# A change to a kernel

A Trainium2 kernel in raw Bass. Each change is traced through the code before it is run; then its result is given, and at the end why.

## The inputs

From the reference program:

~~~python
D_MODEL = 1024
BATCH = 1
SEQ = 128
DEPTH = 2
DEC_BATCH = 1
DEC_SEQ = 256
PAST_LEN = 128
GRID_W = 64
A_HEADS = 4
A_DH = 64
A_DV = 128
B_HEADS = 8
B_DH = 64
NA_ROWS = 8
NA_COLS = 16
C_HEADS = 4
C_DK = 64
C_DV = 128
RET_CHUNK = 128
N_BRANCH = 3
N_EXPERTS = 16
EXPERT_FF = 1024
EC_FACTOR = 2
ROPE_BASE = 10000.0
EPS = 1e-6
Q_BLOCK = 128
NEG_INF = -1e30
A_QK = A_HEADS * 2 * A_DH
A_V = A_HEADS * A_DV
B_W = B_HEADS * B_DH
C_QK = C_HEADS * C_DK
C_V = C_HEADS * C_DV
D_IN = 2 * A_QK + A_V + 3 * B_W + 2 * C_QK + 2 * C_V + N_BRANCH * D_MODEL
kernel_name = 'hybrid_diffusion_trunk_step'
~~~

The reference program's inputs, by name, type and shape:

~~~text
x_prompt: float32 [1, 128, 1024]
x_sample: float32 [1, 256, 1024]
cache_a_k: float32 [1, 2, 128, 4, 2, 64]
cache_a_v: float32 [1, 2, 128, 4, 128]
cache_b_k: float32 [1, 2, 128, 8, 64]
cache_b_v: float32 [1, 2, 128, 8, 64]
state_c_fwd: float32 [1, 2, 4, 64, 128]
state_c_bwd: float32 [1, 2, 4, 64, 128]
c: float32 [1, 1024]
c_ctx: float32 [1024]
w_mod: float32 [2, 1024, 6144]
b_mod: float32 [2, 6144]
norm_mix: float32 [2, 1024]
norm_ffn: float32 [2, 1024]
w_in: float32 [2, 1024, 7680]
diff_lambda: float32 [2, 4, 64]
diff_norm: float32 [2, 512]
na_rpb: float32 [2, 8, 15, 31]
ret_decay: float32 [2, 2, 4]
ret_norm: float32 [2, 512]
w_proj_a: float32 [2, 512, 1024]
w_proj_b: float32 [2, 512, 1024]
w_proj_c: float32 [2, 512, 1024]
w_out: float32 [2, 1024, 1024]
w_router: float32 [2, 1024, 16]
w_exp_gate: float32 [2, 16, 1024, 1024]
w_exp_up: float32 [2, 16, 1024, 1024]
w_exp_down: float32 [2, 16, 1024, 1024]
norm_final: float32 [1024]
~~~

## The kernel

This version passes the check below. Parts that the changes do not touch are left out, as marked.

~~~python
import math
from contextlib import ExitStack
import numpy as np
import concourse.bass as bass
from concourse import mybir
F32 = mybir.dt.float32
ALU = mybir.AluOpType
ACT = mybir.ActivationFunctionType
AX_X = mybir.AxisListType.X
P = 128
D = 1024
KD = D // P
NBLK = 3
T = NBLK * P
CTX = slice(0, P)
LAT = slice(P, T)
DEPTH = 2
GRID_W = 64
HEADS_A = 4
HEADS_B = 8
HEADS_C = 4
RPB_ROWS, RPB_COLS = 15, 31
NE = 16
CAP_CTX = 2 * P // NE
CAP_LAT = 2 * (T - P) // NE
SLOTS = CAP_CTX + CAP_LAT
HALF = P // 2
EPS = 1e-6
SCALE = 64 ** -0.5
NEG = -1e30
SLAB = 512
RING = 4
DENSE_SLABS = 32
EXPERT_SLABS = 6
MOD_AHEAD = 4
DVE_MODULATES = ((0, 2, 3, 5, 6), (2, 4, 7))
CONST_AT = {}
# ... lines 38 to 44 left out
CONST_COLS = _at
def shape_constants():
    t = np.zeros((P, CONST_COLS), np.float32)
    def put(name, value):
        a, b = CONST_AT[name]
        t[:, a:b] = value
# ... lines 51 to 80 left out
    put("gather_experts", np.tile(np.eye(32)[:, 0:NE], (4, 1)))
# ... lines 82 to 91 left out
def build(nc, x_rows, cvec, cache_k, cache_v, state_f, state_b, w_mod, layer_vectors, layer_scalars,
          w_in, rpb_rev, w_pa, w_pb, w_pc, w_out, w_router, w_gate, w_up, w_down, norm_final, const_in,
          y_out, new_ak, new_av, new_bk, new_bv, new_sf, new_sb):
    ctx = ExitStack()
    sems = []
    def sb(name, shape):
        return ctx.enter_context(nc.sbuf_tensor(name, shape, F32))
    def sem(name):
        s = ctx.enter_context(nc.semaphore(name))
        sems.append(s)
        return s
    with ctx:
        ring = sb("ring", [P, RING, KD, SLAB])
        xT = sb("xT", [P, KD, T])
        hT = sb("hT", [P, KD, T])
        const = sb("const", [P, CONST_COLS])
        dense = sb("dense", [P, 13824])
        silu_c = sb("silu_c", [P, KD, 32])
        modT = sb("modT", [P, 48, 2])
        scale_mix = sb("scale_mix", [P, KD, 2])
        scale_ffn = sb("scale_ffn", [P, KD, 2])
        vec_rows = sb("vec_rows", [72, P])
        vecT = sb("vecT", [P, 72])
        square = sb("square", [P, 2, T])
        rs = sb("rs", [P, T])
        tmp = sb("tmp", [P, 2, T])
        wide = sb("wide", [P, 2, KD, SLAB])
        wide_cols = wide[:].rearrange("p u k n -> p (u k n)")
        merged = wide_cols[:, 0:KD * T].rearrange("p (k t) -> p k t", k=KD)
        bias0 = wide_cols[:, KD * T:KD * T + 2048].rearrange("p (r c) -> p r c", c=GRID_W)
        probs = wide_cols[:, KD * T + 2048:KD * T + 2048 + 4 * T].rearrange("p (a b t) -> p a b t", a=2, b=2)
        probsT = wide_cols[:, KD * T + 2048 + 4 * T:KD * T + 2048 + 8 * T].rearrange("p (a b t) -> p a b t", a=2, b=2)
        assert KD * T + 2048 + 8 * T == 2 * KD * SLAB
        akcT = sb("akcT", [P, 4, P])
        bkcT = sb("bkcT", [P, 4, P])
        small = sb("small", [P, 2, 8])
        layer_rows = sb("layer_rows", [P, 4 * 64 + 8 + 2])
        lam_rows = layer_rows[:, 0:256].rearrange("p (a d) -> p a d", a=4)
        decay = layer_rows[:, 256:264]
        layer_c = layer_rows[:, 264:266]
        lamb = sb("lamb", [P, 8])
        gain_a = sb("gain_a", [P, 4])
# ... lines 134 to 143 left out
        def c_(name):
            a, b = CONST_AT[name]
            return const[:, a:b]
# ... lines 147 to 149 left out
        AQ, AK, BQ, BK, CQ, CK, CG = 0, 4, 8, 12, 16, 18, 20
# ... lines 151 to 173 left out
        def carve(n):
            nonlocal at
            at += n
            return dense[:, at - n:at]
# ... lines 178 to 194 left out
        psum = ctx.enter_context(nc.psum_tensor("psum", [P, 8, SLAB], F32))
        Z = [0, 1]
        S = [2, 3]
        TR = [4, 7]
        O = [5, 6]
        slab_in = [sem(f"slab_in{i}") for i in range(EXPERT_SLABS)]
        mod_in = [ctx.enter_context(nc.semaphore(f"mod_in{i}")) for i in range(MOD_AHEAD)]
        router_in = sem("router_in")
        rows_in = sem("rows_in")
        small_in = sem("small_in")
# ... lines 205 to 216 left out
        c_ready = sem("c_ready")
        c_zero = sem("c_zero")
        vec_tr = sem("vec_tr")
        vec_ready = sem("vec_ready")
# ... lines 221 to 321 left out
        V, A_, G, M = nc.vector, nc.scalar, nc.gpsimd, nc.tensor
        def chain(eng, s):
            n = 0
            def then(ins):
                nonlocal n
                n += 1
                ins.then_inc(s, 1)
                eng.wait_ge(s, n)
            return then
        def clear_all(used):
            with nc.Block() as block:
                @block.sync
                def _(sp):
                    for s in used[0::5]:
                        sp.sem_clear(s)
                @block.tensor
                def _(pe):
                    for s in used[1::5]:
                        pe.sem_clear(s)
                @block.vector
                def _(dve):
                    for s in used[2::5]:
                        dve.sem_clear(s)
                @block.scalar
                def _(sc):
                    for s in used[3::5]:
                        sc.sem_clear(s)
                @block.gpsimd
                def _(pool):
                    for s in used[4::5]:
                        pool.sem_clear(s)
        def mod_ahead(sp, of_layer, j):
            sp.dma_start(ring[:, j], w_mod[of_layer].rearrange("(k p) n -> p k n", p=P)[:, :, j * SLAB:(j + 1) * SLAB]
                         ).then_inc(mod_in[j], 16)
        def sum_squares(dve, first):
            dve.wait_ge(sq_ready, first + 2)
            V.tensor_tensor(sum_sq, square[:, 0, :], square[:, 1, :], ALU.add).then_inc(sq_used, 2)
            for k in range(2, KD):
                dve.wait_ge(sq_used, first + k)
                dve.wait_ge(sq_ready, first + k + 1)
                V.tensor_tensor(sum_sq, sum_sq, square[:, k % 2, :], ALU.add).then_inc(sq_used, 1)
        def transpose(out, in_):
            n = in_.shape[0]
            return M.matmul(out, in_, ident[0:n, 0:n], start=True, stop=True, is_transpose=True)
        x_in = hT[:].rearrange("p k t -> p (k t)").rearrange("p (b d) -> p b d", b=NBLK)
        with nc.Block() as block:
            @block.sync
            def _(sp):
                sp.dma_start(vec_rows[0:2 * KD, :], cvec.rearrange("g (k p) -> (g k) p", p=P)).then_inc(rows_in, 16)
                sp.dma_start(const[:], const_in).then_inc(rows_in, 16)
                sp.dma_start(x_in, x_rows.rearrange("(b p) d -> p b d", p=P)).then_inc(rows_in, 16)
                for j in range(MOD_AHEAD):
                    mod_ahead(sp, 0, j)
            @block.tensor
            def _(pe):
                pe.wait_ge(rows_in, 48)
                for k in range(KD):
                    if k >= 4:
                        pe.wait_ge(x_ev, k - 3)
                    for b in range(NBLK):
                        last = transpose(psum[:, k % 4, b * P:(b + 1) * P], x_in[:, b, k * P:(k + 1) * P])
                    last.then_inc(x_tr, 1)
                transpose(psum[:, 4, 0:2 * KD], vec_rows[0:2 * KD, :]).then_inc(vec_tr, 1)
            @block.vector
            def _(dve):
                for k in range(KD):
                    dve.wait_ge(x_tr, k + 1)
                    V.tensor_copy(xT[:, k, :], psum[:, k % 4, 0:T]).then_inc(x_ev, 1)
            @block.gpsimd
            def _(pool):
                G.memset(silu_c[:], 0.0).then_inc(c_zero, 1)
                G.memset(w_r[:], 0.0)
            @block.scalar
            def _(sc):
                sc.wait_ge(vec_tr, 1)
                sc.wait_ge(c_zero, 1)
                A_.activation(silu_c[:, :, 0:2].rearrange("p k g -> p g k"),
                              psum[:, 4, 0:2 * KD].rearrange("p (g k) -> p g k", g=2), ACT.Silu).then_inc(c_ready, 1)
        clear_all([rows_in, x_tr, x_ev, vec_tr, c_zero, c_ready])
        with nc.Fori(0, DEPTH) as layer:
            with nc.Block() as block:
                START_FILL = [("mod", 0), ("mod", 1), ("modT", 0), ("mod", 2), ("modT", 1), ("mod", 3), ("modT", 2), ("modT", 3)]
                Z_FIRST = 11
                A_FILL = [[("z", Z_FIRST + t)] for t in range(14)]
                B_FILL = ([[("norm", t), ("z", 25 + t)] for t in range(4)] + [[("z", 25 + t)] for t in range(4, 8)]
                          + [[("mod", 4), ("mod", 5)], [("modT", 4), ("mod", 6), ("modT", 5)], [("mod", 7), ("modT", 6), ("mod", 8)],
                             [("modT", 7), ("mod", 9), ("modT", 8)], [("mod", 10), ("modT", 9), ("mod", 11)], [("modT", 10), ("modT", 11)]])
                FILL = START_FILL + [("z", g) for g in range(Z_FIRST)] + [x for step in A_FILL + B_FILL for x in step]
                FILLERS = len(FILL)
                def f_of(kind, i):
                    return FILL.index((kind, i))
                def mod_rows(j):
                    if j < 4:
                        return probsT.rearrange("p a b t -> p (a b t)")[:, (j % 2) * SLAB:(j % 2 + 1) * SLAB]
                    return (square, tmp)[j % 2][:].rearrange("p u t -> p (u t)")[:, 0:SLAB]
                parts_start = probsT.rearrange("p a b t -> p (a b t)")[:, 2 * SLAB:2 * SLAB + P]
                def mod_parts(j):
                    return parts_start[:, 32 * j:32 * j + 32] if j < 4 else rs[:, 32 * (j - 4):32 * (j - 3)]
                Z_GROUPS = ([(0, j, "T") for j in range(4)] + [(1, j, "T") for j in range(4)]
                            + [(2, j, "rows") for j in range(NBLK)]
                            + [(3, j, "T") for j in range(4)] + [(4, j, "T") for j in range(4)]
                            + [(5, j, "rows") for j in range(NBLK)]
                            + [(6, j, "T") for j in range(4)] + [(7, j, "rows") for j in range(NBLK)]
                            + [(8, j, "T") for j in range(4)])
                SCATTER_ORDER = [4 * (q // 2) + 2 * half + q % 2 for q in range(4) for half in range(2)]
                UNITS = 12
                A_STEPS = UNITS + 2
                SLABS = ([("mod", j) for j in range(MOD_AHEAD)] + [("w_in", j) for j in range(9)] + [("mod", j) for j in range(4, 12)]
                         + [x for b in range(3) for x in (("w_in", 9 + 2 * b), ("branch", b), ("w_in", 10 + 2 * b))] + [("w_out", 0), ("w_out", 1)])
                assert len(SLABS) == DENSE_SLABS
                def slab_source(n):
                    kind, j = SLABS[n]
                    w = [w_pa, w_pb, w_pc][j] if kind == "branch" else {"mod": w_mod, "w_in": w_in, "w_out": w_out}[kind]
                    rows = w[layer].rearrange("(k p) n -> p k n", p=P)
                    return rows if kind == "branch" else rows[:, :, j * SLAB:(j + 1) * SLAB]
                def slab_into(n):
                    if SLABS[n][0] == "branch":
                        return ring[:, n % RING].rearrange("p k n -> p (k n)").rearrange("p (k n) -> p k n", k=4)
                    return ring[:, n % RING]
                def expert_slab(s):
                    return ring[:, s] if s < RING else wide[:, s - RING]
                def chunk_ready_wait(eng, mixer, k):
                    by_dve = DVE_MODULATES[mixer]
                    if k in by_dve:
                        eng.wait_ge(h_dve, (len(DVE_MODULATES[0]) if mixer else 0) + by_dve.index(k) + 1)
                    else:
                        eng.wait_ge(h_act, (KD - len(DVE_MODULATES[0]) if mixer else 0) + sum(c not in by_dve for c in range(k)) + 1)
                def wait_slab_free(eng, n):
                    kind, j = SLABS[n]
                    if kind == "mod":
                        eng.wait_ge(z_full, f_of("mod", j) + 1)
                    elif kind == "w_in" and j < 9:
                        last_group = max(g for g, (slab, _, _) in enumerate(Z_GROUPS) if slab == j)
# ... lines 455 to 462 left out
                def _(sp):
                    sp.dma_start(vec_rows[:], layer_vectors[layer]).then_inc(small_in, 16)
                    sp.dma_start(layer_rows[:], bass.AP(layer_scalars.tensor, layer_scalars.offset + layer * 266, [[0, P], [1, 266]])).then_inc(small_in, 16)
                    sp.dma_start(kc_rows, cache_k[layer]).then_inc(keys_in, 16)
                    for n in range(MOD_AHEAD, DENSE_SLABS):
                        wait_slab_free(sp, n - RING)
                        sp.dma_start(slab_into(n), slab_source(n)).then_inc(slab_in[n % RING], 16)
                        if n == MOD_AHEAD + 2:
                            sp.dma_start(vc_rows, cache_v[layer]).then_inc(values_in, 16)
                            sp.dma_start(w_r[:, :, 0:NE], w_router[layer].rearrange("(k p) e -> p k e", p=P)).then_inc(router_in, 16)
                            for d, src in enumerate((state_f, state_b)):
                                sp.dma_start(state0[:, d], src[layer].rearrange("(c i) k e -> (i k) c e", c=2)).then_inc(state_in, 16)
                            for b in range(2):
                                for half in range(2):
                                    q_row = 2 * b + half
                                    skew = bass.AP(rpb_rev.tensor,
                                                   rpb_rev.offset + layer * (HEADS_B * RPB_ROWS * RPB_COLS) + ((7 - q_row) * HEADS_B * RPB_COLS + 15 - (GRID_W - 1)),
                                                   [[1, GRID_W], [RPB_COLS, 4 * HEADS_B], [1, GRID_W]])
                                    sp.dma_start(bias[b][GRID_W * half:GRID_W * (half + 1)], skew).then_inc(bias_in, 16)
                    def load(expert, s):
                        w = (w_gate, w_up, w_down)[s // 2]
                        sp.dma_start(expert_slab(s), w[layer, expert].rearrange("(k p) n -> p k n", p=P)[:, :, (s % 2) * SLAB:(s % 2 + 1) * SLAB]
                                     ).then_inc(slab_in[s], 16)
                    def wait_used(expert, s):
                        sp.wait_ge((gate_h, up_h, down_full)[s // 2], expert * 2 + (s % 2 + 1))
                    for s in (0, 1, 5, 2, 3, 4):
                        if s < RING:
                            wait_slab_free(sp, DENSE_SLABS - RING + s)
                        elif s == 5:
                            sp.wait_ge(br_read, 3 * KD)
                        else:
                            sp.wait_ge(w_full, KD)
                            sp.wait_ge(stored, 32)
                        load(0, s)
                    with sp.Fori(0, NE - 1) as expert:
                        for s in range(EXPERT_SLABS):
                            wait_used(expert, s)
                            load(expert + 1, s)
                    for j in range(MOD_AHEAD):
                        wait_used(NE - 1, j)
                        mod_ahead(sp, DEPTH - 1 - layer, j)
                @block.gpsimd
                def _(pool):
                    link = chain(pool, pool_link)
                    pool.wait_ge(decay_exp, 1)
                    four = [P, 4, P]
                    link(G.tensor_tensor(in_decay[:], in_decay[:], c_("is_below").unsqueeze(1).to_broadcast(four), ALU.mult))
                    link(G.tensor_tensor(bwd_decay[:], bwd_decay[:], c_("is_above").unsqueeze(1).to_broadcast(four), ALU.mult))
                    G.tensor_tensor(in_decay[:], in_decay[:], bwd_decay[:], ALU.add).then_inc(in_decay_ready, 1)
                    pool.wait_ge(bias_in, 64)
                    for b in bias:
                        G.tensor_tensor(b, b, c_("window").unsqueeze(1).to_broadcast([P, 32, GRID_W]), ALU.add).then_inc(bias_ready, 1)
                    pool.wait_ge(cg_exp, 1)
                    G.tensor_scalar(cg_sig, cg_sig, 1.0, None, ALU.add).then_inc(cg_one, 1)
                    pool.wait_ge(br_full, 3 * KD)
                    G.memset(acc, 0.0).then_inc(acc_zero, 1)
                @block.tensor
                def _(pe):
                    def slab_here(n):
                        pe.wait_ge(slab_in[n % RING], 16 * (n // RING))
                    def bank_free(f):
                        if f >= 2:
                            pe.wait_ge(z_read, f - 1)
                        return Z[f % 2]
                    def norm_sum(bank, n):
                        pe.wait_ge(sq_used, n)
                        M.matmul(psum[:, bank, 0:T], ones, sum_sq, start=True, stop=True).then_inc(nsum, 1)
# ... lines 530 to 543 left out
                    def mod_transposed(j):
                        f = f_of("modT", j)
                        pe.wait_ge(z_read, max(f_of("mod", j) + 1, f - 1))
                        for c in range(4):
                            last = transpose(psum[:, Z[f % 2], c * P:(c + 1) * P], mod_rows(j)[:, c * P:(c + 1) * P])
                        last.then_inc(z_full, 1)
                    def z_group(g):
                        slab, j, kind = Z_GROUPS[g]
                        n = SLABS.index(("w_in", slab))
                        f = f_of("z", g)
                        if j == 0:
                            slab_here(n)
                        bank = bank_free(f)
                        cols = slice(j * P, (j + 1) * P)
                        for k in range(KD):
                            if g == 0:
                                chunk_ready_wait(pe, 0, k)
                            if kind == "T":
                                last = M.matmul(psum[:, bank, 0:T], ring[:, n % RING, k, cols], hT[:, k, :], start=k == 0, stop=k == KD - 1)
                            else:
                                last = M.matmul(psum[:, bank, :], hT[:, k, cols], ring[:, n % RING, k, :], start=k == 0, stop=k == KD - 1)
                        last.then_inc(z_full, 1)
                    def a_norm(t):
                        f = f_of("norm", t)
                        pe.wait_ge(a_sq, t + 1)
                        M.matmul(psum[:, bank_free(f), 0:T], ones, square[:, t % 2, :], start=True, stop=True).then_inc(z_full, 1)
                    def rotated(c):
                        pe.wait_ge(z_read, f_of("z", c) + 1)
                        if c == 0:
                            pe.wait_ge(rs_ready, 1)
                        if c >= 2:
                            pe.wait_ge(rope_done, c - 1)
                        M.matmul(psum[:, S[c % 2], 0:2 * P], c_("rot"), zT[:, AQ + c, LAT], start=True, stop=True).then_inc(rot_full, 1)
                    def fill(step):
                        for kind, i in step:
                            {"mod": mod_slab, "modT": mod_transposed, "z": z_group, "norm": a_norm}[kind](i)
                    fill(START_FILL[:3])
                    pe.wait_ge(small_in, 16 * 2)
                    transpose(psum[:, TR[1], 0:72], vec_rows[:, :]).then_inc(vec_tr, 1)
                    norm_sum(S[0], KD)
                    fill(START_FILL[3:])
                    for g in range(Z_FIRST):
                        z_group(g)
                        if g >= 2 and g - 2 < 8:
                            rotated(g - 2)
                    pe.wait_ge(keys_in, 16)
                    for rows, bank in ((akc_rows, O[0]), (bkc_rows, O[1])):
                        for c in range(4):
                            last = transpose(psum[:, bank, c * P:(c + 1) * P], rows[:, c * P:(c + 1) * P])
                        last.then_inc(kc_tr, 1)
                    def keys_in_rows(first, bank):
                        for c in range(4):
                            last = transpose(psum[:, bank, c * P:(c + 1) * P], zT[:, first + c, CTX])
                        last.then_inc(ko_tr, 1)
                    keys_in_rows(AK, TR[0])
                    pe.wait_ge(rope_done, 8)
                    pe.wait_ge(kc_ev, 2)
                    pe.wait_ge(values_in, 16)
# ... lines 602 to 687 left out
                    def c_att(h):
                        c, i = divmod(h, 2)
                        part = slice(64 * i, 64 * i + 64)
                        if h >= 2:
                            pe.wait_ge(att_ready, h - 1)
                        for b in range(NBLK):
                            blk = slice(b * P, (b + 1) * P)
                            last = M.matmul(psum[:, S[h % 2], blk], zT[part, CK + c, blk], zT[part, CQ + c, blk], start=True, stop=True)
                        last.then_inc(att_full, 1)
# ... lines 697 to 714 left out
                    def c_mean(h):
                        if h == 0:
                            pe.wait_ge(st_ev, 1)
                        pe.wait_ge(co_read, h + 1)
                        if h >= 1:
                            pe.wait_ge(ccen, h)
                        M.matmul(psum[:, TR[0], 0:T], ones, c_raw[:, h % 2, :], start=True, stop=True).then_inc(cmean_full, 1)
                    def c_var(h):
                        pe.wait_ge(csq, h + 1)
                        if h >= 1:
                            pe.wait_ge(crs, h)
                        M.matmul(psum[:, TR[1], 0:T], ones, square[:, h % 2, :], start=True, stop=True).then_inc(cvar_full, 1)
                    for m in range(3 * KD):
                        branch, j = divmod(m, KD)
# ... lines 729 to 800 left out
                    def gather(e, blocks):
                        for b in blocks:
                            for half in range(2):
                                last = M.matmul(psum[HALF * half:HALF * (half + 1), O[0], :], pick[:, e, b, :],
                                                h_rows[:, b, half * SLAB:(half + 1) * SLAB], start=b == 0, stop=b == NBLK - 1)
                            if b == NBLK - 1:
                                last.then_inc(xg_full, 1)
                    def gathered_transposed(expert):
                        pe.wait_ge(xg_read, expert + 1)
                        for q in range(4):
                            last = transpose(psum[:, O[1], q * P:(q + 1) * P], xg[:, q * P:(q + 1) * P])
                        last.then_inc(xt_full, 1)
                    def expert_step(pair, e, last_expert):
                        def nth(per_expert, x):
                            return pair * (2 * per_expert) + (e * per_expert + x)
                        def product(s, bank, signal, lhs):
                            before = DENSE_SLABS // RING - 1 if s < RING else 0
                            pe.wait_ge(slab_in[s], pair * (16 * 2) + 16 * (before + e + 1))
                            w = expert_slab(s)
                            for k in range(KD):
                                for half in range(2):
                                    last = M.matmul(psum[HALF * half:HALF * (half + 1), bank, (s % 2) * 256:(s % 2 + 1) * 256], lhs(k),
                                                    w[:, k, half * 256:(half + 1) * 256], start=k == 0, stop=k == KD - 1)
                            last.then_inc(signal, 1)
                        def xg_half(k):
                            return xgT[:, k % 4, k // 4, :]
# ... lines 827 to 872 left out
                def _(sc):
                    link = chain(sc, act_link)
                    def squares(first):
                        for k in range(KD):
                            if first + k >= 2:
                                sc.wait_ge(sq_used, first + k - 1)
                            if first:
                                sc.wait_ge(w_read, k + 1)
                            A_.activation(square[:, k % 2, :], xT[:, k, :], ACT.Square).then_inc(sq_ready, 1)
                    def inverse_rms(bank, n):
                        sc.wait_ge(nsum, n)
                        link(A_.activation(rs[:], psum[:, bank, 0:T], ACT.Ln, scale=1.0 / D, bias=c_("eps")))
                        A_.activation(rs[:], rs[:], ACT.Exp, scale=-0.5).then_inc(rs_ready, 1)
                    def modulate(mixer, scale, shift):
                        for k in range(KD):
                            if k not in DVE_MODULATES[mixer]:
                                sc.wait_ge(norm_mul, mixer * KD + k + 1)
                                for g, cols in enumerate((CTX, LAT)):
                                    last = A_.activation(hT[:, k, cols], hT[:, k, cols], ACT.Identity,
                                                         bias=modT[:, shift + k, g:g + 1], scale=scale[:, k, g:g + 1])
                                last.then_inc(h_act, 1)
                    A_.preload_act_table_set("natural_log_exp_and_others")
                    squares(0)
                    def read_mod(j):
                        f = f_of("mod", j)
                        sc.wait_ge(z_full, f + 1)
                        if j == 4:
                            sc.wait_ge(a_done, 4)
                        A_.activation(mod_rows(j), psum[:, Z[f % 2], :], ACT.Copy).then_inc(z_read, 1)
                    def read_modT(j):
                        f = f_of("modT", j)
                        sc.wait_ge(z_full, f + 1)
                        A_.activation(mod_parts(j).rearrange("p (c q g) -> p c q g", c=4, q=4),
                                      psum[:, Z[f % 2], :].rearrange("p (c q w) -> p c q w", c=4, q=4)[:, :, :, 0:2],
                                      ACT.Copy).then_inc(z_read, 1)
                    def read_z(g):
                        slab, j, kind = Z_GROUPS[g]
                        f = f_of("z", g)
                        sc.wait_ge(z_full, f + 1)
                        if kind == "rows":
                            mixer = {2: 0, 5: 1, 7: 2}[slab]
                            A_.activation(v_rows[:, mixer, j, :], psum[:, Z[f % 2], :], ACT.Copy).then_inc(z_read, 1)
                        else:
                            chunk = {0: AQ, 1: AK, 3: BQ, 4: BK, 6: CQ, 8: CG}[slab] + j
                            s = SCALE if chunk in (CK, CK + 1) else 1.0
                            A_.activation(zT[:, chunk, :], psum[:, Z[f % 2], 0:T], ACT.Copy, scale=s).then_inc(z_read, 1)
                    def read_norm(t):
                        f = f_of("norm", t)
                        sc.wait_ge(z_full, f + 1)
                        if t >= 2:
                            sc.wait_ge(a_done, t - 1)
                        A_.activation(tmp[:, t % 2, :], psum[:, Z[f % 2], 0:T], ACT.Ln, scale=1.0 / P, bias=c_("eps")).then_inc(z_read, 1)
                        sc.wait_ge(z_read, f + 1)
                        A_.activation(tmp[:, t % 2, :], tmp[:, t % 2, :], ACT.Exp, scale=-0.5).then_inc(nrs, 1)
                    def read(step):
                        for kind, i in step:
                            {"mod": read_mod, "modT": read_modT, "z": read_z, "norm": read_norm}[kind](i)
# ... lines 930 to 958 left out
                    for n, (dst, bank) in enumerate(((akcT, O[0]), (bkcT, O[1]))):
                        sc.wait_ge(kc_tr, n + 1)
                        A_.activation(dst[:].rearrange("p c t -> p (c t)"), psum[:, bank, :], ACT.Copy).then_inc(kc_ev, 1)
                    sc.wait_ge(z_read, f_of("z", 10) + 1)
                    sc.dma_start(new_av[layer], v_rows[:, 0, 0, :]).then_inc(v_stored, 16)
                    sc.wait_ge(ko_tr, 1)
                    sc.wait_ge(in_decay_ready, 1)
                    A_.activation(keys_out, psum[:, TR[0], :], ACT.Copy).then_inc(ko_ev, 1)
                    sc.wait_ge(ko_ev, 1)
                    sc.dma_start(new_ak[layer], keys_out).then_inc(ko_st, 16)
# ... lines 969 to 982 left out
                    def read_pT(n):
                        keys = P if n % NBLK == 0 else T
                        sc.wait_ge(pT_full, n + 1)
                        if n >= 2:
                            sc.wait_ge(o_full, n - 1)
                        A_.activation(probsT[:, n % 2, 0, 0:keys], psum[:, TR[0], 0:keys], ACT.Copy).then_inc(pT_act, 1)
                    def read_o(n):
                        mixer, u = divmod(n, UNITS)
                        if u % NBLK == NBLK - 1:
                            c = u // NBLK
                            sc.wait_ge(o_full, n + 1)
                            A_.activation(zT[:, (AQ, BQ)[mixer] + c, :], psum[:, O[c % 2], 0:T], ACT.Copy).then_inc(o_read, 1)
                    for t in range(A_STEPS):
                        if t < UNITS:
# ... lines 997 to 1017 left out
                    sc.wait_ge(ko_st, 16)
                    A_.activation(keys_out, psum[:, TR[0], :], ACT.Copy).then_inc(ko_ev, 1)
                    sc.wait_ge(ko_ev, 2)
                    sc.dma_start(new_bk[layer], keys_out).then_inc(ko_st, 16)
# ... lines 1022 to 1025 left out
                    sc.wait_ge(st_full, 1)
                    A_.activation(ctx_state.rearrange("p d c e -> p (d c e)"), psum[:, TR[0], :], ACT.Copy).then_inc(st_ev, 1)
                    sc.wait_ge(st_ev, 1)
                    for d, out in enumerate((new_sf, new_sb)):
                        sc.dma_start(out[layer].rearrange("(c i) k e -> (i k) c e", c=2), ctx_state[:, d]).then_inc(stored, 16)
                    for m in range(3 * KD):
# ... lines 1032 to 1035 left out
                        if 3 <= m <= HEADS_C + 2:
                            h = m - 3
                            sc.wait_ge(cvar_full, h + 1)
                            if h >= 2:
                                sc.wait_ge(c_done, h - 1)
                            A_.activation(c_rs[:, h % 2, :], psum[:, TR[1], 0:T], ACT.Ln, scale=1.0 / P, bias=c_("eps")).then_inc(crs, 1)
                            sc.wait_ge(crs, h + 1)
                            A_.activation(c_rs[:, h % 2, :], c_rs[:, h % 2, :], ACT.Exp, scale=-0.5).then_inc(crs_read, 1)
                        if 1 <= m <= HEADS_C:
                            h = m - 1
                            sc.wait_ge(co_full, h + 1)
                            if h >= 2:
                                sc.wait_ge(c_done, h - 1)
                            A_.activation(c_raw[:, h % 2, :], psum[:, O[h % 2], 0:T], ACT.Copy).then_inc(co_read, 1)
                        sc.wait_ge(gate_full, m + 1)
                        if m >= 2:
# ... lines 1052 to 1058 left out
                    for n in range(2 * NBLK):
                        sc.wait_ge(hr_tr, n + 1)
                        A_.activation(h_rows[:, n // 2, (n % 2) * 512:(n % 2 + 1) * 512], psum[:, O[n % 2], :], ACT.Copy).then_inc(hr_ev, 1)
                    sc.wait_ge(ko_st, 32)
                    sc.wait_ge(stored, 32)
                    A_.preload_act_table(ACT.Silu)
                    def read_gathered(expert):
                        sc.wait_ge(xg_full, expert + 1)
                        A_.activation(xg, psum[:, O[0], :], ACT.Copy).then_inc(xg_read, 1)
                    def expert_step(pair, e, last_expert):
                        expert = pair * 2 + e
                        sc.wait_ge(gate_h, pair * 4 + (2 * e + 2))
                        A_.activation(act, psum[:, S[0], :], ACT.Silu).then_inc(silu_ready, 1)
                        sc.wait_ge(ht_full, expert + 1)
                        A_.activation(hidT.rearrange("p q h s -> p (q h s)"), psum[:, TR[0], :], ACT.Copy).then_inc(ht_read, 1)
                        if not last_expert:
                            read_gathered(pair * 2 + (e + 1))
                        sc.wait_ge(down_full, pair * 4 + (2 * e + 2))
                        A_.activation(out_rows, psum[:, TR[1], :], ACT.Copy).then_inc(down_read, 1)
                    read_gathered(0)
                    with sc.Fori(0, NE // 2 - 1) as pair:
# ... lines 1080 to 1084 left out
                def _(dve):
                    then = chain(dve, dve_link)
                    def normed(mixer, is_modulated, scale, shift):
                        dve.wait_ge(rs_ready, 1 + mixer)
                        for k in range(KD):
                            V.tensor_tensor(hT[:, k, :], xT[:, k, :], rs[:], ALU.mult).then_inc(norm_mul, 1)
                        is_modulated()
                        for k in DVE_MODULATES[mixer]:
                            dve.wait_ge(norm_mul, mixer * KD + k + 1)
                            for g, cols in enumerate((CTX, LAT)):
                                last = V.tensor_scalar(hT[:, k, cols], hT[:, k, cols], scale[:, k, g:g + 1], modT[:, shift + k, g:g + 1],
                                                       ALU.mult, ALU.add)
                            last.then_inc(h_dve, 1)
                    def first_modulation():
                        dve.wait_ge(z_read, f_of("modT", 3) + 1)
                        then(V.reduce_sum(modT[:, 0:16, :], parts_start.rearrange("p (c q g) -> p c g q", q=4, g=2), axis=AX_X))
                        then(V.tensor_tensor(modT[:, 0:16, :], modT[:, 0:16, :], vecT[:, 0:16].unsqueeze(2).to_broadcast([P, 16, 2]), ALU.add))
                        V.scalar_tensor_tensor(out=scale_mix[:], in0=modT[:, 8:16, :], scalar=1.0,
                                               in1=vecT[:, 48:56].unsqueeze(2).to_broadcast([P, KD, 2]), op0=ALU.add, op1=ALU.mult).then_inc(mod1_ready, 1)
                        dve.wait_ge(mod1_ready, 1)
                    sum_squares(dve, 0)
                    dve.wait_ge(vec_tr, 1)
                    V.tensor_copy(vecT[:], psum[:, TR[1], 0:72]).then_inc(vec_ready, 1)
                    dve.wait_ge(vec_ready, 1)
                    normed(0, first_modulation, scale_mix, 0)
                    dve.wait_ge(small_in, 16 * 2)
                    pairs = lam_rows.rearrange("p (a i) d -> p a i d", i=2)
                    prod = gate_e[0][:, 0:P].rearrange("p (a d) -> p a d", a=2)
# ... lines 1113 to 1168 left out
                    for t in range(A_STEPS):
# ... lines 1170 to 1172 left out
                        if 1 <= t <= UNITS:
# ... lines 1174 to 1176 left out
                            dve.wait_ge(o_full, n - 1)
                            V.tensor_copy(probsT[:, n % 2, 1, 0:keys], psum[:, TR[1], 0:keys]).then_inc(pT_dve, 1)
                        if t < 4:
                            dve.wait_ge(nrs, t + 1)
# ... lines 1181 to 1205 left out
                    V.scalar_tensor_tensor(out=scale_ffn[:], in0=modT[:, 32:40, :], scalar=1.0,
                                           in1=vecT[:, 56:64].unsqueeze(2).to_broadcast([P, KD, 2]), op0=ALU.add, op1=ALU.mult).then_inc(mod2_ready, 1)
                    dve.wait_ge(mod2_ready, 1)
                    dve.wait_ge(in_decay_ready, 1)
# ... lines 1210 to 1245 left out
                    def add_square(k):
                        dve.wait_ge(sq_ready, KD + k + 1)
                        if k:
                            dve.wait_ge(sq_used, KD + k)
                            V.tensor_tensor(sum_sq, sum_sq, square[:, k % 2, :], ALU.add).then_inc(sq_used, 1)
                        else:
                            V.tensor_copy(sum_sq, square[:, 0, :]).then_inc(sq_used, 1)
# ... lines 1253 to 1264 left out
                    dve.wait_ge(lgT_full, 1)
                    V.tensor_copy(tmp[:, 1, :], psum[:, TR[1], 0:T]).then_inc(lgT_read, 1)
                    dve.wait_ge(lg_full, 1)
                    logits = psum[:, TR[0], 0:NBLK * NE].rearrange("p (b e) -> p b e", b=NBLK)
# ... lines 1269 to 1281 left out
                    def then_of(part, ins):
                        steps[part] += 1
                        ins.then_inc(top_link[part], 1)
                    def wait_for(part):
                        if steps[part]:
                            dve.wait_ge(top_link[part], steps[part])
# ... lines 1288 to 1309 left out
                    def choose(e, expert):
                        column = bass.ds(expert, 1)
                        for b in range(NBLK):
                            last = V.tensor_scalar(pick[:, e, b, :], c_("slot"), slot_of[:, b, column], None, ALU.is_equal)
                        last.then_inc(pick_ready, 1)
                        for b in range(NBLK):
                            last = V.tensor_scalar(pick_g[:, e, b, :].rearrange("p (h s) -> p h s", h=2), c_("slot").unsqueeze(1).to_broadcast([P, 2, HALF]),
                                                   slot_of[:, b, column], aff[:, b, column], ALU.is_equal, ALU.mult)
                        last.then_inc(pick_g_ready, 1)
                    def read_gatheredT(expert):
                        dve.wait_ge(xt_full, expert + 1)
                        V.tensor_copy(xgT.rearrange("p q h s -> p (q h s)"), psum[:, O[1], :]).then_inc(xt_read, 1)
                    def residual(k, experts_sum):
                        for g, cols in enumerate((CTX, LAT)):
                            last = V.scalar_tensor_tensor(out=xT[:, k, cols], in0=experts_sum[:, cols], scalar=modT[:, 40 + k, g:g + 1],
                                                          in1=xT[:, k, cols], op0=ALU.mult, op1=ALU.add)
                        return last
# ... lines 1327 to 1352 left out
                    choose(0, 0)
                    read_gatheredT(0)
                    with dve.Fori(0, NE // 2 - 1) as pair:
                        for e in range(2):
                            expert_step(pair, e, False)
                    for e in range(2):
                        expert_step(NE // 2 - 1, e, e == 1)
            clear_all(sems)
        BY_DVE = (3, 5)
        def wait_copied(eng, n):
            if n in BY_DVE:
                eng.wait_ge(rows_dve, BY_DVE.index(n) + 1)
            else:
                eng.wait_ge(rows_act, sum(i not in BY_DVE for i in range(n)) + 1)
        y_rows = hT[:].rearrange("p k t -> p (k t)").rearrange("p (b d) -> p b d", b=NBLK)
        with nc.Block() as block:
            @block.sync
            def _(sp):
                sp.dma_start(vec_rows[0:KD, :], norm_final.rearrange("(k p) -> k p", p=P)).then_inc(small_in, 16)
                for n in range(2 * NBLK):
                    half, b = divmod(n, NBLK)
                    wait_copied(sp, n)
                    cols = slice(half * SLAB, (half + 1) * SLAB)
                    sp.dma_start(y_out[b * P:(b + 1) * P, cols], y_rows[:, b, cols]).then_inc(stored, 16)
                sp.wait_ge(stored, 16 * 2 * NBLK)
                for s in mod_in:
                    sp.wait_ge(s, 16 * (DEPTH + 1))
            @block.scalar
            def _(sc):
                for k in range(KD):
                    if k >= 2:
                        sc.wait_ge(sq_used, k - 1)
                    A_.activation(square[:, k % 2, :], xT[:, k, :], ACT.Square).then_inc(sq_ready, 1)
                sc.wait_ge(nsum, 1)
                link = chain(sc, act_link)
                link(A_.activation(rs[:], psum[:, S[0], 0:T], ACT.Ln, scale=1.0 / D, bias=c_("eps")))
                A_.activation(rs[:], rs[:], ACT.Exp, scale=-0.5).then_inc(rs_ready, 1)
                for n in range(2 * NBLK):
                    if n not in BY_DVE:
                        sc.wait_ge(hr_tr, n + 1)
                        A_.activation(y_rows[:, n % NBLK, (n // NBLK) * SLAB:(n // NBLK + 1) * SLAB], psum[:, n % 4, :], ACT.Copy).then_inc(rows_act, 1)
            @block.vector
            def _(dve):
                sum_squares(dve, 0)
                dve.wait_ge(vec_tr, 1)
                V.tensor_copy(vecT[:, 0:KD], psum[:, TR[1], 0:KD]).then_inc(vec_ready, 1)
                dve.wait_ge(vec_ready, 1)
                dve.wait_ge(rs_ready, 1)
                for k in range(KD):
                    V.scalar_tensor_tensor(out=xT[:, k, :], in0=xT[:, k, :], scalar=vecT[:, k:k + 1], in1=rs[:],
                                           op0=ALU.mult, op1=ALU.mult).then_inc(h_ready, 1)
                for n in BY_DVE:
                    dve.wait_ge(hr_tr, n + 1)
                    V.tensor_copy(y_rows[:, n % NBLK, (n // NBLK) * SLAB:(n // NBLK + 1) * SLAB], psum[:, n % 4, :]).then_inc(rows_dve, 1)
            @block.tensor
            def _(pe):
                pe.wait_ge(small_in, 16)
                transpose(psum[:, TR[1], 0:KD], vec_rows[0:KD, :]).then_inc(vec_tr, 1)
                pe.wait_ge(sq_used, KD)
                M.matmul(psum[:, S[0], 0:T], ones, sum_sq, start=True, stop=True).then_inc(nsum, 1)
                for n in range(2 * NBLK):
                    half, b = divmod(n, NBLK)
                    if b == 0:
                        pe.wait_ge(h_ready, 4 * (half + 1))
                    if n == 0:
                        pe.wait_ge(rs_ready, 1)
                    if n >= 4:
                        wait_copied(pe, n - 4)
                    for j in range(4):
                        last = transpose(psum[:, n % 4, j * P:(j + 1) * P], xT[:, half * 4 + j, b * P:(b + 1) * P])
                    last.then_inc(hr_tr, 1)
_OUTS = [("y_prompt", (1, P, D)), ("y_sample", (1, T - P, D)), ("new_a_k", (1, DEPTH, P, HEADS_A, 2, 64)),
         ("new_a_v", (1, DEPTH, P, HEADS_A, 128)), ("new_b_k", (1, DEPTH, P, HEADS_B, 64)),
         ("new_b_v", (1, DEPTH, P, HEADS_B, 64)), ("new_c_fwd", (1, DEPTH, HEADS_C, 64, 128)),
         ("new_c_bwd", (1, DEPTH, HEADS_C, 64, 128))]
def kernel(**inputs):
# ... lines 1429 to 1454 left out
    for name, value in feeds:
        value = _np.ascontiguousarray(value)
        arrays[f"in_{name}"] = value
        args.append(nc.dram_tensor(f"in_{name}", value.shape, _mybir.dt.from_np(value.dtype), kind="ExternalInput").ap())
    shapes = [("y", (T, D)), ("ak", (DEPTH, P, 512)), ("av", (DEPTH, P, 512)), ("bk", (DEPTH, P, 512)),
              ("bv", (DEPTH, P, 512)), ("sf", (DEPTH, HEADS_C, 64, P)), ("sb", (DEPTH, HEADS_C, 64, P))]
    for name, shape in shapes:
        args.append(nc.dram_tensor(f"out_{name}", shape, _mybir.dt.float32, kind="ExternalOutput").ap())
# ... lines 1463 to 1468 left out
~~~

## The check

Each version is built for the chip and then run in the instruction-level simulator with its race detector on. The run must end, and the outputs must be finite and agree with the reference within bounds. A version can fail by a data race, a semaphore race, a deadlock, NaN or inf, wrong values, a read of memory that it has not written, or a refusal by the build. The simulator fills memory that was never written with NaN and refuses most reads of bytes that still belong to an earlier tile. The race detector takes semaphore waits and drains, with what follows from them, as order. Queue order serves between TensorE's matmuls and transposes, except in the row-tile case below; on another engine it does not order a compute instruction's write after an earlier compute instruction's read, whatever the distance. It also counts as data races, when nothing orders them, two engines on one PSUM bank and 32-partition quadrant, reads included; two matmuls from different row tiles of one tiling mode into one bank and quadrant; and two Pool instructions in which different Q7 cores both read or both write the same 16 partitions, the cores being counted from each operand's start partition. A wait on an engine's compute instruction covers its earlier compute instructions. Most reads of SBUF or PSUM bytes last written under another tensor's name are refused, padding included.

## Change 1, to the kernel above

~~~diff
--- before.py
+++ after.py
@@ -112,6 +112,7 @@
         scale_ffn = sb("scale_ffn", [P, KD, 2])
         vec_rows = sb("vec_rows", [72, P])
         vecT = sb("vecT", [P, 72])
+        final_gain = sb("final_gain", [P, KD])
         square = sb("square", [P, 2, T])
         rs = sb("rs", [P, T])
         tmp = sb("tmp", [P, 2, T])
@@ -368,20 +369,21 @@
             @block.sync
             def _(sp):
                 sp.dma_start(vec_rows[0:2 * KD, :], cvec.rearrange("g (k p) -> (g k) p", p=P)).then_inc(rows_in, 16)
+                sp.dma_start(vec_rows[2 * KD:3 * KD, :], norm_final.rearrange("(k p) -> k p", p=P)).then_inc(rows_in, 16)
                 sp.dma_start(const[:], const_in).then_inc(rows_in, 16)
                 sp.dma_start(x_in, x_rows.rearrange("(b p) d -> p b d", p=P)).then_inc(rows_in, 16)
                 for j in range(MOD_AHEAD):
                     mod_ahead(sp, 0, j)
             @block.tensor
             def _(pe):
-                pe.wait_ge(rows_in, 48)
+                pe.wait_ge(rows_in, 64)
                 for k in range(KD):
                     if k >= 4:
                         pe.wait_ge(x_ev, k - 3)
                     for b in range(NBLK):
                         last = transpose(psum[:, k % 4, b * P:(b + 1) * P], x_in[:, b, k * P:(k + 1) * P])
                     last.then_inc(x_tr, 1)
-                transpose(psum[:, 4, 0:2 * KD], vec_rows[0:2 * KD, :]).then_inc(vec_tr, 1)
+                transpose(psum[:, 4, 0:3 * KD], vec_rows[0:3 * KD, :]).then_inc(vec_tr, 1)
             @block.vector
             def _(dve):
                 for k in range(KD):
@@ -397,14 +399,15 @@
                 sc.wait_ge(c_zero, 1)
                 A_.activation(silu_c[:, :, 0:2].rearrange("p k g -> p g k"),
                               psum[:, 4, 0:2 * KD].rearrange("p (g k) -> p g k", g=2), ACT.Silu).then_inc(c_ready, 1)
+                A_.activation(final_gain[:], psum[:, 4, 2 * KD:3 * KD], ACT.Copy)
         clear_all([rows_in, x_tr, x_ev, vec_tr, c_zero, c_ready])
         with nc.Fori(0, DEPTH) as layer:
             with nc.Block() as block:
                 START_FILL = [("mod", 0), ("mod", 1), ("modT", 0), ("mod", 2), ("modT", 1), ("mod", 3), ("modT", 2), ("modT", 3)]
                 Z_FIRST = 11
                 A_FILL = [[("z", Z_FIRST + t)] for t in range(14)]
-                B_FILL = ([[("norm", t), ("z", 25 + t)] for t in range(4)] + [[("z", 25 + t)] for t in range(4, 8)]
-                          + [[("mod", 4), ("mod", 5)], [("modT", 4), ("mod", 6), ("modT", 5)], [("mod", 7), ("modT", 6), ("mod", 8)],
+                B_FILL = ([[("norm", t), ("z", 25 + t)] for t in range(4)] + [[("z", 25 + t)] for t in range(4, 7)]
+                          + [[("mod", 4), ("mod", 5), ("modT", 4)], [("z", 32), ("modT", 5)], [("mod", 6)], [("mod", 7), ("modT", 6), ("mod", 8)],
                              [("modT", 7), ("mod", 9), ("modT", 8)], [("mod", 10), ("modT", 9), ("mod", 11)], [("modT", 10), ("modT", 11)]])
                 FILL = START_FILL + [("z", g) for g in range(Z_FIRST)] + [x for step in A_FILL + B_FILL for x in step]
                 FILLERS = len(FILL)
@@ -578,9 +581,9 @@
                         for kind, i in step:
                             {"mod": mod_slab, "modT": mod_transposed, "z": z_group, "norm": a_norm}[kind](i)
                     fill(START_FILL[:3])
+                    norm_sum(S[0], KD)
                     pe.wait_ge(small_in, 16 * 2)
                     transpose(psum[:, TR[1], 0:72], vec_rows[:, :]).then_inc(vec_tr, 1)
-                    norm_sum(S[0], KD)
                     fill(START_FILL[3:])
                     for g in range(Z_FIRST):
                         z_group(g)
@@ -1368,7 +1371,6 @@
         with nc.Block() as block:
             @block.sync
             def _(sp):
-                sp.dma_start(vec_rows[0:KD, :], norm_final.rearrange("(k p) -> k p", p=P)).then_inc(small_in, 16)
                 for n in range(2 * NBLK):
                     half, b = divmod(n, NBLK)
                     wait_copied(sp, n)
@@ -1394,20 +1396,15 @@
             @block.vector
             def _(dve):
                 sum_squares(dve, 0)
-                dve.wait_ge(vec_tr, 1)
-                V.tensor_copy(vecT[:, 0:KD], psum[:, TR[1], 0:KD]).then_inc(vec_ready, 1)
-                dve.wait_ge(vec_ready, 1)
                 dve.wait_ge(rs_ready, 1)
                 for k in range(KD):
-                    V.scalar_tensor_tensor(out=xT[:, k, :], in0=xT[:, k, :], scalar=vecT[:, k:k + 1], in1=rs[:],
+                    V.scalar_tensor_tensor(out=xT[:, k, :], in0=xT[:, k, :], scalar=final_gain[:, k:k + 1], in1=rs[:],
                                            op0=ALU.mult, op1=ALU.mult).then_inc(h_ready, 1)
                 for n in BY_DVE:
                     dve.wait_ge(hr_tr, n + 1)
                     V.tensor_copy(y_rows[:, n % NBLK, (n // NBLK) * SLAB:(n // NBLK + 1) * SLAB], psum[:, n % 4, :]).then_inc(rows_dve, 1)
             @block.tensor
             def _(pe):
-                pe.wait_ge(small_in, 16)
-                transpose(psum[:, TR[1], 0:KD], vec_rows[0:KD, :]).then_inc(vec_tr, 1)
                 pe.wait_ge(sq_used, KD)
                 M.matmul(psum[:, S[0], 0:T], ones, sum_sq, start=True, stop=True).then_inc(nsum, 1)
                 for n in range(2 * NBLK):
~~~

### Trace

1. The diff, in order.
   - `final_gain = sb("final_gain", [P, KD])`: new SBUF tensor, 32 bytes per partition.
   - First block, SP: a DMA of `norm_final` into `vec_rows[2 * KD:3 * KD, :]` (rows 16 to 23), on `rows_in`.
   - First block, PE: wait 48 becomes 64; the bank 4 transpose grows from 16 to 24 rows.
   - First block, ACT: an unsignalled Copy of bank 4 columns 16 to 23 into `final_gain`.
   - `B_FILL`: z 32 moves behind mod 4, mod 5, modT 4; mod 6 gets its own step after modT 5.
   - Layer PE: `norm_sum(S[0], KD)` moves before the `small_in` wait and the bank 7 transpose.
   - Last block: the `norm_final` DMA, its transpose and its copy to `vecT` go, with their `small_in`, `vec_tr` and `vec_ready` waits; `scalar=final_gain[:, k:k + 1]`.

2. `rows_in`: four DMAs of 16 now feed it: cvec, norm_final, const, x. `pe.wait_ge(rows_in, 64)` is the complete total. The DMA engine page of the Trainium skill warns that partial counts of a shared semaphore do not tell which bytes landed; only the total is waited for here. The new 8-row DMA still contributes 16. Rows 0:16 and 16:24 do not overlap. `clear_all` lists `rows_in`, so nothing is left over.

3. Transpose of 24 rows. `n = in_.shape[0]` gives 24, so `ident[0:24, 0:24]` and output `psum[:, 4, 0:24]`, matching `0:3 * KD`. All 24 rows are written and waited for. The x transposes use `k % 4`, banks 0 to 3, so bank 4 has this one matmul only, and no other row tile meets it.

4. Does the ACT Copy read bank 4 too early? `sc.wait_ge(vec_tr, 1)` stands before both activations, and the transpose carries the `vec_tr` increment. Columns 16:24 hold row 2*KD+k of `vec_rows`, that is gain k*P+p in partition p: the layout that the old `vecT[:, 0:KD]` had. PSUM to SBUF fp32 on ACT is legal.

5. The Copy has no increment. Its neighbour Silu signals `c_ready`, on which no printed line waits and which `clear_all` clears; `G.memset(w_r[:], 0.0)` is likewise unsignalled, with later users on other engines. Independent of the Block end, later ACT signals cover it: DVE in the last block does `dve.wait_ge(rs_ready, 1)`, raised by a much later ACT compute instruction, and a wait on an engine's compute instruction covers its earlier compute ones. The next printed PE write to bank 4 is `keys_in_rows(AK, TR[0])`, behind many `z_read` waits on ACT. The layer's DMA into all 72 `vec_rows` follows the first Block, whose PE transpose read rows 0:24; that same reuse already existed for rows 0:16 and needs the Block boundary. `vec_tr` shows the transpose done to ACT before ACT can leave that Block.

6. `B_FILL` length. Before: 4 + 4 + 6 = 14. After: 4 + 3 + 7 = 14 = `A_STEPS`. Every filler occurs once: z 25 to 31 then 32; mod 4 to 11; modT 4 to 11. `f_of` looks up positions, so counts follow the new order. Let f be the position of mod 4: mod 5 f+1, modT 4 f+2, z 32 f+3, modT 5 f+4, mod 6 f+5, mod 7 f+6, modT 6 f+7, mod 8 f+8.

7. Ring slots. w_in 8 is n=12, slot 0; mod 4, 5, 6 are n=13, 14, 15 in slots 1, 2, 3; mod 7 is n=16, slot 0. Groups of slab 8 are 29 to 32, so z 32 still reads slot 0 while mod 4 and 5 run. Does mod 7 overwrite slot 0 first? The printed start of `wait_slab_free` takes the maximum group with `slab == j`, which is 32; its wait line is left out, but the group index is now at f+3 wherever `f_of` places it. Is there a cycle? SP holds at n=16 until z 32; before it, PE needs only n=13 and n=14, whose slots wait on groups 21 and 25. mod 6 (n=15) waits on group 28. mod 7 follows z 32. n=17 waits for mod 4, earlier still. No cycle.

8. Semaphore counts. `slab_here(12)` is met at z 29 with `slab_in[0]` at 48; n=16 cannot be issued before z 32, so 64 cannot confuse it. mod 4 needs `slab_in[1]` at 48, from n=5, 9, 13. The body of `mod_slab` is left out.

9. Z banks and transposes. modT 4 waits `max(f + 1, f + 1)`: mod 4 is read into `square`. modT 5 at f+4 waits max(f+2, f+3) = f+3, so mod 5 is in `tmp` and bank Z[f%2] was freed by modT 4's read. z 32 at f+3 waits f+2 (mod 5 read). mod 6 at f+5 needs f+4: z 32 read. modT 6 waits max(f+6, f+6). Two-bank alternation holds.

10. Reuse of rows buffers. read_mod(6) writes `square` after `z_full` reaches f+6, past modT 4 (f+2), which had itself waited for read_mod(4); write after read and write after write both closed. read_mod(7) writes `tmp` after f+7, past modT 5 (f+4). read_mod(8) follows modT 6.

11. `square` and `tmp` are now taken one step sooner, `rs` two (step 7). Can that wait stall for ever? `a_done` comes from the DVE's `if t < 4` part, at steps 0 to 3, on `nrs` up to 4 from norms in steps 0 to 3; step 7 comes well after. `mod_parts(4)` is `rs[:, 0:32]`, whose printed user, `normed(0, ...)`, precedes the A and B steps.

12. PE waiting inside a step on ACT's read of that step: [mod 4, mod 5, modT 4] needs mod 4 read before modT 4 completes the step. The old and new step 10, [mod 7, modT 6, mod 8], has the same two-back dependence at the same residue of the three-unit cycle, and step 7's new wait on `a_done` is closed above. Parts of the step loops are left out.

13. Who needs z 32? It is chunk CG+3, the last gate chunk, used through `cg_sig`. The Exp raising `cg_exp` is on a line left out; the Pool add comes after it. The printed reader of the C gate path is that Pool add, behind `cg_exp`. If the hidden Exp stands after the steps, or is placed by `f_of` there, all holds; the printed lines show no reader at step 7.

14. `norm_sum` moved. It waits `sq_used` at 8. DVE's `sum_squares(dve, 0)` gives 2 + 6 = 8 before `dve.wait_ge(vec_tr, 1)`; ACT's squares wait on `sq_used` alone. So no cycle with the later `vec_tr`. `small_in` comes from SP's first DMAs, which wait on nothing. Banks 2 and 7 differ; `rotated(0)` waits `rs_ready` before writing bank 2.

15. Last block. No printed wait on `small_in`, `vec_tr` or `vec_ready` is left there, so none hangs. The dropped `small_in` wait protected `vec_rows` only. `sum_squares` reaches 8, PE sums into bank 2, ACT raises `rs_ready`, DVE proceeds. DVE writes `xT` in place after `rs_ready`, which covers ACT's square reads of `xT`. PE's n=2 write to bank 2 is behind `pe.wait_ge(rs_ready, 1)` at n=0. `final_gain` is a [P, 1] fp32 pointer scalar at partition 0, the same quadrant as the two tensors. No printed line overwrites it in the layers.

16. Forecast: no failing point appears. The riskiest new access is the DVE read of `final_gain`, closed by `dve.wait_ge(rs_ready, 1)` on a later ACT instruction; the riskiest reordering is z 32 one step later, with slot 0 held by the slab-free wait on group 32. The remaining doubt is the unseen place of the `cg_exp` Exp. The version is expected to pass.

Verdict before the run: it passes the check (chance of passing: 85 in 100).

### Result

The version passed the check.

## Why change 1 passed

A near version failed with a data race:

~~~text
PsumBankConflict: PSUM bank conflict (core 0): Activation READ(psum) and the earlier DVE READ(psum) both use PSUM bank 4, partitions 0-31, and nothing orders them: the earlier instruction is DVE instruction #9 and engine Activation is only synchronized with DVE instructions through #4.
Prior Instruction I-111 : DVE TensorCopy wait:S[vec_tr]>=1 out=[dt.float32@final_gain_set:[[8, 128], [1, 8]]] in=[dt.float32@psum_set+2064:[[4096, 128], [1, 8]]] 
Current Instruction I-120 : ACT Activation wait:S[c_zero]>=1 out=[dt.float32@silu_c_set:[[256, 128], [1, 2], [32, 8]]] in=[dt.float32@psum_set+2048:[[4096, 128], [1, 16]], 0, 1, 0] func=ActivationFunctionType.Silu  update:S[c_ready]++1
~~~

From that version to this one:

~~~diff
--- before.py
+++ after.py
@@ -390,6 +390,4 @@
                     dve.wait_ge(x_tr, k + 1)
                     V.tensor_copy(xT[:, k, :], psum[:, k % 4, 0:T]).then_inc(x_ev, 1)
-                dve.wait_ge(vec_tr, 1)
-                V.tensor_copy(final_gain[:], psum[:, 4, 2 * KD:3 * KD])
             @block.gpsimd
             def _(pool):
@@ -402,4 +400,5 @@
                 A_.activation(silu_c[:, :, 0:2].rearrange("p k g -> p g k"),
                               psum[:, 4, 0:2 * KD].rearrange("p (g k) -> p g k", g=2), ACT.Silu).then_inc(c_ready, 1)
+                A_.activation(final_gain[:], psum[:, 4, 2 * KD:3 * KD], ACT.Copy)
         clear_all([rows_in, x_tr, x_ev, vec_tr, c_zero, c_ready])
         with nc.Fori(0, DEPTH) as layer:
~~~

The easiest place to break was PSUM bank 4 in the first Block. One transpose now delivers 24 columns there: Silu reads 0 to 15, and the gain copy reads 16 to 23. Here ACT issues both reads, behind `sc.wait_ge(vec_tr, 1)`, which orders them after the transpose. Two reads by one engine are no bank conflict.

The near version gave the gain copy to DVE: `V.tensor_copy(final_gain[:], psum[:, 4, 2 * KD:3 * KD])`, behind its own `vec_tr` wait. The message names that pair: I-111 reads at `psum_set+2064` (4*512 + 16) and I-120 at `psum_set+2048`. The columns are disjoint, but the bank is the same and neither engine waits on the other. ACT was synchronized with DVE only through #4, and the copy was #9.

The deciding rule, in the check and in the Trainium skill's PSUM page, is that two engines may not be on one bank and quadrant at once, reads included. On trn2 that page measures ScalarE and VectorE reads colliding even at disjoint columns.

The unsignalled Copy is covered for its reader by the final `dve.wait_ge(rs_ready, 1)`, raised by a later ACT instruction.

The trace in hindsight. The forecast was right. Step 4 came closest to deciding it: it puts `vec_tr` ahead of both activations. It never asks which engines read bank 4, so it does not state that both readers must be one engine or be ordered by a wait; step 3 considers only matmuls there. Step 5 rightly carries the unsignalled Copy to `rs_ready`. The counts of steps 6 to 10 hold on recount: 14 steps, z 32 at f+3, mod 7 at f+6. Steps 7, 8, 11, 12 and 13 lean on lines left out (the wait in `wait_slab_free`, `mod_slab`, the `a_done` increment, the step loops, the `cg_exp` Exp); the pass settles those doubts for the simulator.

To carry over. When a value is added to a PSUM bank that another instruction already reads, check which engines read that bank and quadrant, not just that columns differ: either keep the reads on one engine or order them with a wait.
